# A change to a kernel

A Trainium2 kernel in raw Bass. Each change is traced through the code before it is run; then its result is given, and at the end why.

## The inputs

From the reference program:

~~~python
D_MODEL = 1024
BATCH = 1
SEQ = 512
DEPTH = 2
HEAD_DIM = 64
N_GROUP_HEADS = 4
GROUP_WIDTH = N_GROUP_HEADS * HEAD_DIM
N_MIXERS = 4
MIX_WIDTH = N_MIXERS * GROUP_WIDTH
ROPE_THETA = 500000.0
ROPE_FRACTION = 4
RMS_EPS = 1e-6
MOBA_BLOCK = 256
MOBA_TOPK = 3
MOBA_Q_CHUNK = 16
RWKV_DECAY_LORA = 64
RWKV_A_LORA = 64
RWKV_GATE_LORA = 128
RWKV_LN_EPS = 64e-5
RWKV_SPLITS = [GROUP_WIDTH, RWKV_DECAY_LORA, GROUP_WIDTH, GROUP_WIDTH, RWKV_A_LORA, RWKV_GATE_LORA]
RWKV_WIDTH = sum(RWKV_SPLITS)
SGU_CHUNK = 128
DIFF_QK_DIM = HEAD_DIM // 2
DIFF_Q_BLOCK = 128
DIFF_SUBLN_EPS = 1e-5
A_COLS = 3 * GROUP_WIDTH
B_COLS = RWKV_WIDTH
C_COLS = 2 * GROUP_WIDTH
D_COLS = 3 * GROUP_WIDTH
IN_WIDTH = A_COLS + B_COLS + C_COLS + D_COLS
N_EXPERT_GROUPS = 4
EXPERTS_PER_GROUP = 8
N_EXPERTS = N_EXPERT_GROUPS * EXPERTS_PER_GROUP
EXPERT_TOPK = 2
EXPERT_FF = D_MODEL // 2
MOE_ROW_BLOCK = 128
kernel_name = 'hybrid_moba_rwkv7_sgu_diffattn_hmoe'
~~~

The reference program's inputs, by name, type and shape:

~~~text
x: float32 [1, 512, 1024]
norm1_g: float32 [2, 1024]
w_in: float32 [2, 1024, 3072]
rwkv_mu: float32 [2, 1024]
rwkv_w0: float32 [2, 256]
rwkv_w2: float32 [2, 64, 256]
rwkv_a0: float32 [2, 256]
rwkv_a2: float32 [2, 64, 256]
rwkv_g2: float32 [2, 128, 256]
rwkv_kk: float32 [2, 256]
rwkv_ka: float32 [2, 256]
rwkv_rk: float32 [2, 4, 64]
rwkv_ln_g: float32 [2, 256]
rwkv_ln_b: float32 [2, 256]
sgu_ln_g: float32 [2, 256]
sgu_ln_b: float32 [2, 256]
sgu_w: float32 [2, 4, 128, 128]
sgu_b: float32 [2, 4, 128]
diff_lq1: float32 [2, 32]
diff_lk1: float32 [2, 32]
diff_lq2: float32 [2, 32]
diff_lk2: float32 [2, 32]
diff_subln_g: float32 [2, 64]
w_out: float32 [2, 1024, 1024]
norm2_g: float32 [2, 1024]
router_group_w: float32 [2, 1024, 4]
router_group_b: float32 [2, 4]
router_expert_w: float32 [2, 1024, 32]
router_expert_b: float32 [2, 32]
moe_w_gate: float32 [2, 32, 1024, 512]
moe_w_up: float32 [2, 32, 1024, 512]
moe_w_down: float32 [2, 32, 512, 1024]
final_g: float32 [1024]
~~~

## The kernel

This version passes the check below. Parts that the changes do not touch are left out, as marked.

~~~python
import math
from contextlib import ExitStack
import concourse.bass as bass
from concourse import mybir
import numpy as np
F32 = mybir.dt.float32
I32 = mybir.dt.int32
U8 = mybir.dt.uint8
ALU = mybir.AluOpType
ACT = mybir.ActivationFunctionType
AX = mybir.AxisListType
P = 128
SEQ, D, DEPTH = 512, 1024, 2
NT = SEQ // P
KD = D // P
HEADS, HD, GW = 4, 64, 256
NE, GROUPS, EPG, FF = 32, 4, 8, 512
KF = FF // P
CAP = 64
NOV = (2 * SEQ - NE) // CAP
ROWS = (NE + NOV) * CAP
ZB_N = 4
ZEROING = -(-(NE + NOV) // ZB_N) + -(-NOV // ZB_N)
NR = GROUPS + NE
BN = 512
NEG = -1.0e30
RMS_EPS, SUBLN_EPS, LN_EPS, RWKV_LN_EPS = 1e-6, 1e-5, 1e-5, 64e-5
LOG_DECAY = -math.exp(-0.5)
WARM = 24
UNITS_PER_STEP = [1] * 15 + [2, 1] * 3 + [1] * 12 + [0] * 2
LEVELS = [1, 2, 4, 8, 16, 32, 64]
def layout(fields):
    at, out = 0, {}
    for name, n in fields:
        out[name] = (at, n)
        at += n
    return out, at
CF, NCF = layout([("ident", P), ("causal", P), ("unit", 4 * P), ("head", P), ("ones", P),
                  ("cosA", NT * 8), ("sinA", NT * 8), ("cosD", NT * 4), ("sinD", NT * 4),
                  ("down4", GROUPS), ("down8", EPG), ("slot0", NE), ("hop", NE), ("blocks", NOV)])
PC, NPC = layout([("g1", KD), ("mu", 8), ("w0", 2), ("a0", 2), ("kk", 2), ("ka", 2), ("rk", 2),
                  ("lng", 2), ("lnb", 2), ("sgub", HEADS), ("g2", KD)])
PR, NPR = layout([("sgug", GW), ("sgub", GW), ("subln", HD), ("lq1", 32), ("lk1", 32), ("lq2", 32),
                  ("lk2", 32), ("lam", 1), ("oml", 1), ("rb", NR)])
def build(nc, x, w_in, w_out, pcol, prow, w2a2, g2, sguT, router, norm2_g, w_gate, w_up, w_down,
          final_g, cf, cm, out):
    ctx, of_layer = ExitStack(), ExitStack()
    with ctx:
        def sb(name, n, dt=F32):
            return ctx.enter_context(nc.sbuf_tensor(name, [P, n], dt))
        def view(t, lo, n, pat=None, **kw):
            v = t[:, lo:lo + n]
            return v.rearrange(pat, **kw) if pat else v
        sems = []
        def sem(name):
            sems.append(of_layer.enter_context(nc.semaphore(name)))
            return sems[-1]
        X = sb("X", NT * D)
        XNTb = sb("XNT", KD * SEQ)
        RING = sb("RING", 6 * 4096)
        TOK = sb("TOK", 4 * 2048)
        XSb = sb("XS", 8 * SEQ)
        SC = sb("SCAN", 4096)
# ... lines 64 to 67 left out
        OMU = sb("OMU", 8)
        OKA = sb("OKA", 2)
        RT = sb("ROUTER", KD * NR)
        SM = sb("SMALL", 300)
        IDX = sb("IDX", 8, I32)
        WT = sb("WT", 8)
        OVI = sb("OVI", NOV + 1, I32)
        PSALL = ctx.enter_context(nc.psum_tensor("banks", [P, 8 * BN], F32))
        PS = [PSALL[:, i * BN:(i + 1) * BN] for i in range(8)]
        def cst(name):
            lo, n = CF[name]
            return CFs[:, lo:lo + n]
        def pc(name, i):
            return PCs[:, PC[name][0] + i:PC[name][0] + i + 1]
        def pr(name):
            lo, n = PR[name]
            return PRs[:, lo:lo + n]
        X3 = X[:, :].rearrange("p (i d) -> p i d", i=NT)
        XNT = XNTb[:, :].rearrange("p (k t) -> p k t", k=KD)
        QKT = view(XNTb, 0, 2048, "p (j t) -> p j t", j=4)
        PB = view(XNTb, 2048, 2048, "p (b m t) -> p b m t", b=2, m=2)
        MT = view(XNTb, 0, 3072, "p (j t) -> p j t", j=6)
        SLOT = [RING[:, s * 4096:(s + 1) * 4096] for s in range(6)]
        SC0 = 3 * 4096
        XN = view(RING, SC0, 4096, "p (i d) -> p i d", i=NT)
        WORK = [view(RING, SC0 + 516 * i, 516) for i in range(7)]
        UB = view(RING, SC0, 4096, "p (u n) -> p u n", u=8)
        DB = view(RING, SC0 + 4096, 1024, "p (u n) -> p u n", u=8)
        EB = view(RING, SC0 + 5120, 1024, "p (u n) -> p u n", u=8)
        MB = view(RING, SC0 + 6144, 1024, "p (u n) -> p u n", u=8)
        FIN = [view(RING, SC0 + 6144 + 512 * i, 512) for i in range(2)]
        TT = view(RING, SC0 + 7168, 1536, "p (w m n) -> p w m n", w=3, m=4)
        ZB = view(RING, SC0 + 8704, 128)
        SA = view(RING, SC0 + 8832, 128)
        ST = view(RING, SC0 + 8960, 128)
        PT = view(RING, SC0 + 9088, 1024, "p (b t) -> p b t", b=2)
        Y = view(RING, SC0 + 10112, 1024, "p (c t) -> p c t", c=2)
        W2A2 = view(RING, SC0 + 11136, 256)
        G2 = view(RING, SC0 + 11392, 256)
        SGT = view(RING, SC0 + 11648, 512, "p (h t) -> p h t", h=HEADS)
        TK = [view(TOK, b * 2048, 2048, "p (i n) -> p i n", i=NT) for b in range(4)]
        QKV = {"A": TK[0], "D": TK[2]}
        BLOCK_TO = [TK[0], TK[1], TK[3], TK[2]]
        VAD, UV = TK[1], TK[3]
        XS = XSb[:, :].rearrange("p (g t) -> p g t", g=8)
        AR = view(SC, 0, 2048, "p (c m w t) -> p c m w t", c=2, m=4, w=2)
        BT = view(SC, 2048, 1024, "p (c t) -> p c t", c=2)
        KT = view(SC, 3072, 1024, "p (c t) -> p c t", c=2)
# ... lines 116 to 118 left out
        XR = view(TOK, 4096, 1024)
        XT = view(TOK, 6144, KD * P, "p (k s) -> p k s", k=KD)
        HS = view(XSb, 0, 256)
        HID = view(XSb, 256, 256)
        HT = view(XSb, 512, 256, "p (j s) -> p j s", j=2)
        YS = [view(XSb, 1280 + b * 512, 512) for b in range(2)]
        YG = [view(TOK, n * 1024, 1024) for n in range(8)]
        RW = view(XSb, 3328, 768)
        PICKS = view(XSb, 1024, (NT + 2) * NE)
        small_at = [0]
        def small(n):
            lo = small_at[0]
            small_at[0] += n
            assert small_at[0] <= 300
            return SM[:, lo:lo + n]
        ss1, rs1, ss2, rs2 = small(4), small(4), small(4), small(4)
        epend, enbeg, carry = small(8), small(8), small(8)
        nmx, sums, rsum = small(48), small(48), small(48)
        lamt, lamv = small(4), small(1)
        bnv, bns, srs = small(8), small(24), small(4)
        dss = small(16)
        xslots = nc.dram_tensor("x_slots", (ROWS, D), F32).ap()
        yslots = nc.dram_tensor("y_slots", (ROWS, D), F32).ap()
        xs_e = xslots.rearrange("(e s) d -> e s d", s=CAP)
        ys_e = yslots.rearrange("(e s) d -> e s d", s=CAP)
        def y_rows(e):
            return ys_e[bass.ds(e, 1)].rearrange("a s (n d) -> (a n) s d", n=2)
        xs_2 = xslots[0:NE * CAP].rearrange("(c s) d -> c s d", s=2 * CAP)
        wg_v = w_gate.rearrange("l e (p k) f -> (l e) p (k f)", p=P)
        wu_v = w_up.rearrange("l e (p k) f -> (l e) p (k f)", p=P)
        wd_v = w_down.rearrange("l e (k p) d -> (l e) p k d", p=P)
        const_in = ctx.enter_context(nc.semaphore("const_in"))
        x_in = ctx.enter_context(nc.semaphore("x_in"))
        first_norm = ctx.enter_context(nc.semaphore("first_norm"))
        slots_zeroed = ctx.enter_context(nc.semaphore("slots_zeroed"))
        zero_tile = ctx.enter_context(nc.semaphore("zero_tile"))
        masks_made = ctx.enter_context(nc.semaphore("masks_made"))
        scattered = ctx.enter_context(nc.semaphore("scattered"))
        gathered = [ctx.enter_context(nc.semaphore(f"gathered{n}")) for n in range(8)]
        with nc.Block() as block:
            @block.sync
            def _(sp):
                sp.dma_start(X3, x.rearrange("b (i p) d -> p (b i) d", p=P)).then_inc(x_in, 16)
                sp.dma_start(CFs[:, :], cf).then_inc(const_in, 16)
                sp.dma_start(SLOT[5][:, 0:14 * P], cm).then_inc(const_in, 16)
                sp.wait_ge(const_in, 32)
            @block.vector
            def _(dve):
                dve.wait_ge(const_in, 32)
                nc.vector.tensor_copy(CMs[:, :], SLOT[5][:, 0:14 * P]).then_inc(masks_made, 1)
                dve.wait_ge(first_norm, 4)
                nc.vector.tensor_scalar(rs1, ss1, 1.0 / D, RMS_EPS, ALU.mult, ALU.add).then_inc(first_norm, 1)
                dve.wait_ge(first_norm, 6)
                nc.vector.reciprocal(rs1, rs1).then_inc(first_norm, 1)
            @block.scalar
            def _(act):
                act.wait_ge(x_in, 16)
                for i in range(NT):
                    nc.scalar.activation(XNTb[:, i * D:(i + 1) * D], X3[:, i, :], ACT.Square,
                                         accum_out=ss1[:, i:i + 1]).then_inc(first_norm, 1)
                act.wait_ge(first_norm, 5)
                nc.scalar.activation(rs1, rs1, ACT.Sqrt).then_inc(first_norm, 1)
            @block.gpsimd
            def _(pool):
                nc.gpsimd.memset(XR, 0.0).then_inc(zero_tile, 1)
        params_in, pcol_in = sem("params_in"), sem("pcol_in")
        g2row_in = sem("g2row_in")
        slot_full = [sem(f"slot_full{s}") for s in range(6)]
        prep_done = sem("prep_done")
        n1_squares, n1_scaled = sem("n1_squares"), sem("n1_scaled")
        n1_turned = sem("n1_turned")
        n1_copied_a, n1_copied_v = sem("n1_copied_a"), sem("n1_copied_v")
        proj_ps, xs_scaled, xs_mixed, proj_copied = sem("proj_ps"), sem("xs_scaled"), sem("xs_mixed"), sem("proj_copied")
        lora_in = sem("lora_in")
        vec, gp, root_in, root_out = sem("vec"), sem("gp"), sem("root_in"), sem("root_out")
        cs_ready, exps_ready, scan_in, kk_sq = sem("cs_ready"), sem("exps_ready"), sem("scan_in"), sem("kk_sq")
        gelu_done, sgu_v, sgu_ps, sgu_w = sem("gelu_done"), sem("sgu_v"), sem("sgu_ps"), sem("sgu_w")
        roped = {m: sem(f"roped{m}") for m in "AD"}
        mix = {}
        for m in "AD":
            mix[m] = {n: sem(f"{n}{m}") for n in (
                "qk_ps", "qk_copied", "scores", "maxed", "exped", "probs", "pt_ps", "pt_copied", "o_ps", "o_done",
                "eye", "prod_ps", "prod_masked", "turn_ps", "turned", "m1_ps", "m1_copied",
                "de_ps", "de_merged", "z_ps", "z_copied", "sa_ps", "sa_copied", "y_ps", "y_copied", "s_ps", "s_done",
                "fin_in", "fin_ps", "fin_sq", "y_done") if (n, m) != ("probs", "A")}
        mixed_done, mt_ps, mt_a, mt_v = sem("mixed_done"), sem("mt_ps"), sem("mt_a"), sem("mt_v")
        res_ps, res_added = sem("res_ps"), sem("res_added")
        n2_squares, n2_scaled, n2_turned, n2_copied_a, n2_copied_v = (
            sem("n2_squares"), sem("n2_scaled"), sem("n2_turned"), sem("n2_copied_a"), sem("n2_copied_v"))
        logits, exp_in, exp_done, chosen, ranks, routed = sem("logits"), sem("exp_in"), sem("exp_done"), sem("chosen"), sem("ranks"), sem("routed")
        route_in, rt_scaled = sem("route_in"), sem("rt_scaled")
        xt_ps, xt_copied = sem("xt_ps"), sem("xt_copied")
        gate_ps, up_ps, gated, hidden = sem("gate_ps"), sem("up_ps"), sem("gated"), sem("hidden")
        ht_ps, ht_copied = sem("ht_ps"), sem("ht_copied")
        pe_passed = sem("pe_passed")
        y2_ps, y2_copied, y2_stored = sem("y2_ps"), sem("y2_copied"), [sem("y2_stored0"), sem("y2_stored1")]
        ov_in, ov_rows, ov_out, ov_st, ov_free, ov_end = (sem(f"ov_{n}") for n in ("in", "rows", "out", "st", "free", "end"))
        combined = sem("combined")
        rows_full, rows_sent = sem("rows_full"), sem("rows_sent")
        lam_in, sgu_done = sem("lam_in"), sem("sgu_done")
        PROJ = ([("b", g) for g in range(8)] + [("t", (0, 0))] + [("l", n) for n in range(6)]
                + [("n", c) for c in range(2)] + [("t", (0, i)) for i in range(1, NT)]
                + [("t", (b, i)) for b in range(1, 4) for i in range(NT)])
        LATE = PROJ.index(("t", (1, 1)))
        bank_of = [g % 8 if g < LATE else (0, 5)[g % 2] for g in range(len(PROJ))]
        def mixer_steps():
            steps = ([("P", q) for q in range(4)] + ["T"] + [("L", n) for n in range(1, 7)] + [(part, ch) for ch in range(4) for part in "ZBS"]
                     + ["F", "G"])
            rwkv = [(c, m, step) for c, m in ((0, "A"), (1, "D")) for step in steps]
            rwkv.remove((0, "A", "G"))
            units = [(m, u) for m in "AD" for u in range(18)]
            for g in range(LATE, len(PROJ)):
                yield "proj", (g,)
                for _ in range(4 if g == LATE else 1):
                    yield "rwkv", rwkv.pop(0)
                if PROJ[g] == ("t", (2, NT - 1)):
                    yield "sgu_in", ()
                if PROJ[g] == ("t", (3, 1)):
                    yield "sgu_out", ()
            for n, step in enumerate(rwkv):
                yield "rwkv", step
                for mu in [units.pop(0) for _ in range(UNITS_PER_STEP[n])]:
                    yield "attn", mu
        def run_mixers(**do):
            for kind, args in mixer_steps():
                if kind in do:
                    do[kind](*args)
        def copied(*group):
            return PROJ.index(group) - 7
        BLOCK_USED = [4, 8] + [PROJ.index(("t", (b, NT - 1))) + 1 for b in range(4)]
        MT_OF = {0: 0, 1: 1, 4: 2, 5: 3, 6: 4, 7: 5}
        unit_of = [(i, h) for i in range(NT) for h in range(HEADS)]
        with nc.Fori(0, DEPTH) as layer:
            with nc.Block() as block:
                @block.sync
                def _(sp):
                    one = bass.ds(layer, 1)
                    sp.dma_start(PCs[:, :], pcol[one].rearrange("a p n -> p (a n)")).then_inc(pcol_in, 16)
                    for n in range(6):
# ... lines 258 to 271 left out
                    def load(e, h, waits):
                        for m, v in enumerate((wg_v, wu_v, wd_v)):
                            s = (2 + 3 * h + m) % 6
                            sp.wait_ge(*waits[m])
                            src = v[bass.ds(layer * NE + e, 1)]
                            if m < 2:
                                sp.dma_start(SLOT[s], src.rearrange("a p n -> p (a n)")).then_inc(slot_full[s], 16)
                            else:
                                sp.dma_start(SLOT[s].rearrange("p (k d) -> p k d", k=KF),
                                             src.rearrange("a p k d -> p (a k) d")).then_inc(slot_full[s], 16)
# ... lines 282 to 284 left out
                    def load_rows(c):
                        sp.dma_start(XR, xs_2[bass.ds(c, 1)].rearrange("a s d -> s (a d)")).then_inc(rows_full, 16)
                    sp.wait_ge(rows_sent, 1)
                    load_rows(0)
                    with sp.Fori(1, NE // 2) as i:
                        sp.wait_ge(xt_ps, i)
                        load_rows(i)
                        for h in range(2):
                            e = 2 * i + h
                            load(e, h, [(gate_ps, e - 1), (up_ps, e - 1), (y2_ps, e - 1)])
                    sp.wait_ge(routed, 3)
                    nov = sp.value_load(OVI[0:1, NOV:NOV + 1], min_val=0, max_val=NOV)
                    sp.wait_ge(xt_ps, NE // 2)
                    sp.wait_ge(y2_ps, NE - 1)
                    sp.sem_inc(ov_free, 1)
                    with sp.If(nov > 0):
                        with sp.Fori(0, nov) as j:
                            e = sp.value_load(OVI[0:1, bass.ds(j, 1)], min_val=0, max_val=NE - 1)
                            w = layer * NE + e
                            sp.wait_ge(ov_free, j + 1)
                            sp.dma_start(XR[0:CAP, :], xs_e[bass.ds(j + NE, 1)].rearrange("a s d -> s (a d)")).then_inc(ov_rows, 16)
# ... lines 306 to 309 left out
                            sp.wait_ge(ov_out, j + 1)
                            sp.dma_start(y_rows(j + NE), YS[0]).then_inc(ov_st, 16)
                            sp.wait_ge(ov_st, 16 * (j + 1))
                            sp.sem_inc(ov_free, 1)
                    sp.sem_inc(ov_end, 1)
                @block.tensor
                def _(pe):
# ... lines 317 to 324 left out
                    def project(g):
# ... lines 326 to 352 left out
                        elif kind == "n":
                            pe.wait_ge(kk_sq, a + 1)
                            mm(bank[:, :], cst("head"), WORK[5 + a][:, 0:SEQ], start=True, stop=True).then_inc(proj_ps, 1)
                        else:
                            w, c = divmod(a, 2)
# ... lines 358 to 362 left out
                            if w == 0:
                                last = mm(bank[:, :], W2A2[0:64, cols], XS[0:64, 0, :], start=True, stop=True)
                            elif w == 1:
                                last = mm(bank[:, :], W2A2[64:128, cols], XS[64:128, 0, :], start=True, stop=True)
                            else:
                                pe.wait_ge(lora_in, 2)
                                last = mm(bank[:, :], G2[:, cols], XS[:, 5, :], start=True, stop=True)
                            last.then_inc(proj_ps, 1)
                    for g in range(LATE):
                        project(g)
                    def mix_positions():
                        pe.wait_ge(sgu_v, 1)
                        pe.wait_ge(sgu_w, 1)
                        for i in range(NT):
                            for h in range(HEADS):
                                last = mm(PS[6 + i // 2][:, (i % 2) * GW + h * HD:(i % 2) * GW + (h + 1) * HD],
                                          SGT[:, h, :], UV[:, i, GW + h * HD:GW + (h + 1) * HD], start=True, stop=True)
                        last.then_inc(sgu_ps, 1)
                    def rwkv(c, m, step):
# ... lines 382 to 385 left out
                        if step[0] == "P":
# ... lines 387 to 391 left out
                            for u in range(2 * step[1], 2 * step[1] + 2):
# ... lines 393 to 396 left out
                                ar = head(AR[:, c, ch, :, :], j).rearrange("p w t -> p (w t)")
                                mm(bank[:, 0:256], head(BT[:, c, t], j), ar, start=True, stop=True)
                                mm(bank[:, 256:512], head(KT[:, c, t], j), ar, start=True, stop=True).then_inc(s["prod_ps"], 1)
                            for j in range(2 if step[1] == 3 else 0):
                                for ch in range(4):
                                    last = mm(PS[3 + j][:, ch * P:(ch + 1) * P], head(AR[:, c, ch, 0, :], j),
                                              head(BT[:, c, ch * P:(ch + 1) * P], j), start=True, stop=True)
                                last.then_inc(s["prod_ps"], 1)
                        elif step == "T":
# ... lines 406 to 410 left out
                        elif step[0] == "L":
                            n = step[1]
                            for q in range(2):
# ... lines 414 to 418 left out
                                for w in range(4):
                                    u = 4 * q + w
                                    last = mm(PS[1 + q][:, w * P:(w + 1) * P], UB[:, u, 0:P], DB[:, u, :], start=True, stop=True)
                                last.then_inc(s["m1_ps"], 1)
                            for q in range(2):
                                pe.wait_ge(s["m1_copied"], 2 * (n - 1) + q + 1)
                                for side in range(2):
# ... lines 426 to 431 left out
                                    for w in range(4):
                                        u = 4 * q + w
                                        if side == 0:
                                            last = mm(PS[3][:, w * P:(w + 1) * P], EB[:, u, :], MB[:, u, :], start=True, stop=True)
                                        else:
                                            last = mm(PS[4][:, w * P:(w + 1) * P], MB[:, u, :], EB[:, u, :], start=True, stop=True)
                                    last.then_inc(s["de_ps"], 1)
                        elif step[0] == "Z":
# ... lines 440 to 446 left out
                            if ch:
                                last = mm(PS[1][:, 0:P], AR[:, c, ch, 0, :], ST, start=False, stop=True)
                            last.then_inc(s["z_ps"], 1)
                        elif step[0] == "B":
                            ch = step[1]
                            pe.wait_ge(s["z_copied"], ch + 1)
                            for j in range(2):
                                last = mm(PS[2][:, hc(j)], EB[:, 2 * ch + j, :], ZB[:, hc(j)], start=True, stop=True)
                            last.then_inc(s["sa_ps"], 1)
                        elif step[0] == "S":
                            ch = step[1]
                            pe.wait_ge(s["sa_copied"], ch + 1)
                            if ch < 3:
                                mm(PS[4][:, 0:P], TT[:, 0, ch, :], SA, start=True, stop=False)
                                last = mm(PS[4][:, 0:P], TT[:, 1, ch, :], TT[:, 2, ch, :], start=False, stop=True)
                                last.then_inc(s["s_ps"], 1)
                            if ch:
                                pe.wait_ge(s["y_copied"], ch)
                            for j in range(2):
                                u, o = 2 * ch + j, PS[3][j * HD:(j + 1) * HD, 0:P]
                                mm(o, SA[:, hc(j)], UB[:, u, 128:256], start=True, stop=False)
                                last = mm(o, v(ch, j), UB[:, u, 384:512], start=False, stop=(ch == 0))
                            if ch:
                                last = mm(PS[3][:, 0:P], ST, AR[:, c, ch, 1, :], start=False, stop=True)
                            last.then_inc(s["y_ps"], 1)
                        elif step == "F":
                            pe.wait_ge(s["y_copied"], 4)
                            mm(PS[1][:, :], cst("head"), Y[:, c, :], start=True, stop=True).then_inc(s["fin_ps"], 1)
                            pe.wait_ge(s["fin_in"], 1)
                            mm(PS[2][:, :], cst("head"), FIN[0], start=True, stop=True).then_inc(s["fin_ps"], 1)
                            pe.wait_ge(s["fin_sq"], 1)
                            mm(PS[3][:, :], cst("head"), FIN[1], start=True, stop=True).then_inc(s["fin_ps"], 1)
                    def attn(m, u):
                        s, nm = mix[m], 2 if m == "D" else 1
# ... lines 481 to 491 left out
                        if u < 16:
                            i, h = unit_of[u]
                            w = (i + 1) * P
                            for a in range(nm):
# ... lines 496 to 502 left out
                                bank = PS[5 + n % 2]
                                mm(bank[:, 0:w], QKT[rows, h // 2, i * P:w], QKT[rows, 2 + h // 2, 0:w], start=True, stop=False)
                                mm(bank[:, i * P:w], ident, cst("causal"), start=False, stop=True).then_inc(s["scores"], 1)
                        if 1 <= u <= 16:
                            i, h = unit_of[u - 1]
# ... lines 508 to 527 left out
                    def turn_outputs(j, bank, src, t):
                        for i in range(NT):
                            last = tr(PS[bank][:, i * P:(i + 1) * P], src[:, i, t * P:(t + 1) * P], ident)
                        last.then_inc(mt_ps, 1)
# ... lines 532 to 535 left out
                    def turn_x(i):
                        pe.wait_ge(res_added, 5 + i)
                        if i >= 2:
                            pe.wait_ge(n2_copied_a, i - 1)
                            pe.wait_ge(n2_copied_v, i - 1)
                        for k in range(KD):
                            last = tr(PS[2 * (i % 2) + k // 4][:, (k % 4) * P:(k % 4 + 1) * P], X3[:, i, k * P:(k + 1) * P], ident)
                        last.then_inc(n2_turned, 1)
                    def route_logits(i):
                        rw = RT[:, :].rearrange("p (k n) -> p k n", k=KD)
                        pe.wait_ge(n2_copied_a, i + 1)
                        pe.wait_ge(n2_copied_v, i + 1)
                        pe.wait_ge(rt_scaled, 1)
                        for k in range(KD):
                            last = mm(PS[4][:, i * NR:(i + 1) * NR], X2T[:, i, k, :], rw[:, k, :], start=(k == 0), stop=(k == KD - 1))
                        last.then_inc(logits, 1)
# ... lines 552 to 578 left out
                    for b in range(NT):
                        lo = b + 1 if b else 0
                        mm(PS[2][:, lo * NE:(NT + 1) * NE], cst("ones"), PICKS[:, (lo - b) * NE:(NT + 1 - b) * NE], start=(b == 0), stop=False)
                    mm(PS[2][:, 0:(NT + 1) * NE], before_me, PICKS[:, NE:], start=False, stop=True).then_inc(ranks, 1)
                    for n in range(WARM):
                        mm(PS[5][:, :], ident, XNT[:, n % KD, :], start=True, stop=True)
                    def turn_rows(n, done):
                        rows = XR[0:n, :].rearrange("s (p k) -> s p k", k=KD)
                        for k in range(KD):
                            last = tr(PS[k // 4][:, (k % 4) * P:(k % 4) * P + n], rows[:, :, k], ident[0:n, 0:n])
                        last.then_inc(done, 1)
                    def gate_or_up(w, bank, h):
                        w = w.rearrange("p (k n) -> p k n", k=KD)
                        for k in range(KD):
                            for f in range(2):
                                last = mm(bank[f * CAP:(f + 1) * CAP, 0:256], XT[:, k, h * CAP:(h + 1) * CAP], w[:, k, f * 256:(f + 1) * 256],
                                          start=(k == 0), stop=(k == KD - 1))
                        return last
                    def turn_hidden(done):
                        for j in range(2):
                            last = tr(PS[4][:, j * P:(j + 1) * P], HID[:, j * P:(j + 1) * P], ident)
                        last.then_inc(done, 1)
                    def down(w):
                        w = w.rearrange("p (k d) -> p k d", k=KF)
                        for k in range(KF):
                            f, j = divmod(k, 2)
                            for n in range(2):
                                last = mm(PS[5][n * CAP:(n + 1) * CAP, :], HT[:, j, f * CAP:(f + 1) * CAP], w[:, k, n * BN:(n + 1) * BN],
                                          start=(k == 0), stop=(k == KF - 1))
                        return last
                    full0 = (3, 3, 2, 0, 0, 0)
                    def weights(m, i, h):
                        slot = (2 + 3 * h + m) % 6
                        pe.wait_ge(slot_full[slot], 16 * (i + full0[slot] + 1))
                        return SLOT[slot]
                    def expert(i, h, last=False):
                        e = 2 * i + h
                        if h == 0:
                            pe.wait_ge(xt_copied, i + 1)
                        gate_or_up(weights(0, i, h), PS[2], h).then_inc(gate_ps, 1)
                        gate_or_up(weights(1, i, h), PS[3], h).then_inc(up_ps, 1)
                        if h == 1 and not last:
                            pe.wait_ge(rows_full, 16 * (i + 2))
                            pe.sem_inc(pe_passed, 1)
                            turn_rows(P, xt_ps)
                        pe.wait_ge(hidden, e + 1)
                        turn_hidden(ht_ps)
                        pe.wait_ge(y2_copied, e + 1)
                        pe.wait_ge(ht_copied, e + 1)
                        down(weights(2, i, h)).then_inc(y2_ps, 1)
                    pe.wait_ge(route_in, 1)
                    pe.wait_ge(rows_full, 16)
                    turn_rows(P, xt_ps)
                    with pe.Fori(0, NE // 2 - 1) as i:
                        for h in range(2):
                            expert(i, h)
                    expert(NE // 2 - 1, 0)
                    expert(NE // 2 - 1, 1, last=True)
                    nov = pe.value_load(OVI[0:1, NOV:NOV + 1], min_val=0, max_val=NOV)
                    with pe.If(nov > 0):
                        pe.wait_ge(y2_copied, NE + 1)
                        with pe.Fori(0, nov) as j:
                            pe.wait_ge(ov_rows, 16 * (j + 1))
                            pe.sem_inc(pe_passed, 1)
                            turn_rows(CAP, xt_ps)
                            pe.wait_ge(xt_copied, NE // 2 + 1 + j)
# ... lines 645 to 649 left out
                            pe.wait_ge(ht_copied, NE + 1 + j)
                            down(SLOT[4]).then_inc(y2_ps, 1)
                    pe.nop()
                @block.scalar
                def _(act):
                    ac = nc.scalar.activation
                    roots = [0]
                    def root(t):
                        roots[0] += 1
                        act.wait_ge(root_in, roots[0])
                        ac(t, t, ACT.Sqrt).then_inc(root_out, 1)
# ... lines 661 to 666 left out
                    for g in range(8):
                        act.wait_ge(proj_ps, g + 1)
                        ac(XS[:, g, :], PS[g][:, :], ACT.Copy, scale=OMU[:, g:g + 1]).then_inc(xs_scaled, 1)
                        if g == 0:
                            with act.If(layer < 1):
                                act.wait_ge(zero_tile, 1)
                                for rows, first in ((xs_e, 0), (ys_e, NE)):
                                    for e in range(first, NE + NOV, ZB_N):
                                        n = min(ZB_N, NE + NOV - e)
                                        act.dma_start(rows[e:e + n, :, :].rearrange("e s d -> s e d"),
# ... lines 677 to 702 left out
                    def decays(c):
                        act.wait_ge(cs_ready, c + 1)
                        if c:
                            act.wait_ge(scan_in, 1)
                        ac(WORK[4], WORK[0], ACT.Exp).then_inc(exps_ready, 1)
                        ac(WORK[2], WORK[0], ACT.Exp, scale=-1.0).then_inc(exps_ready, 1)
# ... lines 709 to 714 left out
                    def gelus():
                        act.wait_ge(lam_in, 1)
                        ac(lamt[:, 0:2], lamt[:, 0:2], ACT.Exp).then_inc(lam_in, 1)
                        act.wait_ge(proj_copied, copied("t", (2, NT - 1)))
                        for t in range(2):
                            ac(UV[:, 2 * t:2 * t + 2, :], UV[:, 2 * t:2 * t + 2, :], ACT.Gelu).then_inc(gelu_done, 1)
                        root(srs)
# ... lines 722 to 771 left out
                                act.wait_ge(s["o_ps"], u - 2)
                            ac(PT[:, (u - 1) % 2, 0:w], PS[7][:, 0:w], ACT.Copy).then_inc(s["pt_copied"], 1)
                    run_mixers(proj=take, rwkv=rwkv, attn=attn, sgu_in=gelus)
                    for j in range(4):
                        act.wait_ge(mt_ps, j + 1)
                        ac(MT[:, j, :], PS[1 + j][:, :], ACT.Copy).then_inc(mt_a, 1)
                    root(dss)
                    def copy_x(i):
                        act.wait_ge(n2_turned, i + 1)
                        ac(X2T[:, i, 0:4, :].rearrange("p k t -> p (k t)"), PS[2 * (i % 2)][:, :], ACT.Copy).then_inc(n2_copied_a, 1)
                    for i in range(NT):
                        act.wait_ge(res_added, 5 + i)
                        ac(TOK[:, i * D:(i + 1) * D], X3[:, i, :], ACT.Square, accum_out=ss2[:, i:i + 1]).then_inc(n2_squares, 1)
                        if i:
                            copy_x(i - 1)
                        root(rs2[:, i:i + 1])
                    copy_x(NT - 1)
                    act.wait_ge(exp_in, 1)
                    ac(RW[:, 640:640 + 16], RW[:, 640:640 + 16], ACT.Exp).then_inc(exp_done, 1)
                    act.wait_ge(exp_in, 2)
                    ac(RW[:, 656:660], RW[:, 656:660], ACT.Exp).then_inc(exp_done, 1)
                    with act.Fori(0, NE // 2) as i:
                        for h in range(2):
                            e = 2 * i + h
                            act.wait_ge(gate_ps, e + 1)
                            ac(HS, PS[2][:, 0:256], ACT.Silu).then_inc(gated, 1)
                            act.wait_ge(y2_copied, e + 2)
                            act.dma_start(y_rows(e), YS[h]).then_inc(y2_stored[h], 16)
                    nov = act.value_load(OVI[0:1, NOV:NOV + 1], min_val=0, max_val=NOV)
                    with act.If(nov > 0):
                        with act.Fori(0, nov) as j:
                            act.wait_ge(gate_ps, NE + 1 + j)
                            ac(HS, PS[2][:, 0:256], ACT.Silu).then_inc(gated, 1)
                    for i in range(NT):
                        act.wait_ge(combined, 2 * i + 2)
                        ac(XNTb[:, i * D:(i + 1) * D], X3[:, i, :], ACT.Square, accum_out=ss1[:, i:i + 1]).then_inc(n1_squares, 1)
                    root(rs1)
                @block.vector
                def _(dve):
                    V = nc.vector
                    count, roots = [0], [0]
                    def link(ins):
                        count[0] += 1
                        ins.then_inc(vec, 1)
                        dve.wait_ge(vec, count[0])
                    def root(out, ss, scale, eps):
                        V.tensor_scalar(out, ss, scale, eps, ALU.mult, ALU.add).then_inc(root_in, 1)
                        roots[0] += 1
                        dve.wait_ge(root_out, roots[0])
                    def rstd(out, ss, scale, eps):
                        root(out, ss, scale, eps)
                        link(V.reciprocal(out, out))
                    for i in range(NT):
                        V.tensor_scalar(XN[:, i, :], X3[:, i, :], rs1[:, i:i + 1], None, ALU.mult).then_inc(n1_scaled, 1)
# ... lines 826 to 888 left out
                    def gate_u():
                        dve.wait_ge(sgu_ps, 1)
                        for h in range(HEADS):
                            for t in range(2):
                                ps = PS[6 + t][:, :].rearrange("p (i n) -> p i n", i=2)[:, :, h * HD:(h + 1) * HD]
                                u = UV[:, 2 * t:2 * t + 2, h * HD:(h + 1) * HD]
                                link(V.scalar_tensor_tensor(u, ps, pc("sgub", h), u, ALU.add, ALU.mult))
                        dve.sem_inc(sgu_done, 1)
                    def finish(c, m, part):
                        y = Y[:, c, :]
# ... lines 899 to 907 left out
                        else:
                            link(V.tensor_tensor(y, y, XS[:, (0, 5)[c], :], ALU.mult))
                            dve.sem_inc(mix[m]["y_done"], 1)
                    def rwkv(c, m, step):
                        s = mix[m]
# ... lines 913 to 954 left out
                        elif step == "F":
# ... lines 956 to 965 left out
                            root(FIN[1], PS[3][:, :], 1.0 / HD, RWKV_LN_EPS)
                            dve.sem_inc(s["fin_in"], 1)
                        elif step == "G":
                            for part in range(5):
                                finish(c, m, part)
                    def attn(m, u):
# ... lines 972 to 985 left out
                        if u < 16:
                            i, h = unit_of[u]
                            w = (i + 1) * P
                            for a in range(nm):
                                n = nm * u + a
                                dve.wait_ge(s["scores"], n + 1)
                                V.tensor_reduce(nmx[:, base + n:base + n + 1], PS[5 + n % 2][:, 0:w], AX.X, ALU.max, negate=True).then_inc(s["maxed"], 1)
                        if u >= 2:
                            n = u - 2
# ... lines 995 to 1013 left out
                    for i in range(NT):
                        link(V.tensor_tensor(o[:, i], o[:, i], pr("subln")[:, None, :].to_broadcast([P, HEADS, HD]), ALU.mult))
                    dve.sem_inc(mixed_done, 1)
                    for j in range(4, 6):
                        dve.wait_ge(mt_ps, j + 1)
                        V.tensor_copy(MT[:, j, :], PS[1 + j][:, :]).then_inc(mt_v, 1)
                    def copy_x(i):
                        dve.wait_ge(n2_turned, i + 1)
                        V.tensor_copy(X2T[:, i, 4:8, :].rearrange("p k t -> p (k t)"), PS[2 * (i % 2) + 1][:, :]).then_inc(n2_copied_v, 1)
                    def scale_x(i):
                        V.scalar_tensor_tensor(XN2[:, i, :], X3[:, i, :], rs2[:, i:i + 1], G2ROW, ALU.mult, ALU.mult).then_inc(n2_scaled, 1)
# ... lines 1025 to 1044 left out
                    L = rv(0, NT * NR).rearrange("p (i n) -> p i n", i=NT)
# ... lines 1046 to 1048 left out
                    def first_max(vals, n, down, top, hot):
                        t3 = top[:, :, None]
                        wide = [P, NT, n]
                        link(V.tensor_reduce(top, vals, AX.X, ALU.max))
                        link(V.tensor_tensor(hot, vals, t3.to_broadcast(wide), ALU.is_equal))
                        link(V.tensor_tensor(hot, hot, down[:, None, :].to_broadcast(wide), ALU.mult))
                        link(V.tensor_reduce(rv(760, 4), hot, AX.X, ALU.max))
                        link(V.tensor_tensor(hot, hot, rv(760, 4)[:, :, None].to_broadcast(wide), ALU.is_equal))
# ... lines 1057 to 1097 left out
                    wide = [P, NT, NE]
                    link(V.tensor_scalar(sl, rk, CAP - 0.5, None, ALU.is_ge))
                    link(V.tensor_tensor(sl, sl, hop[:, None, :].to_broadcast(wide), ALU.mult))
                    link(V.tensor_tensor(sl, sl, rk, ALU.add))
                    link(V.tensor_tensor(sl, sl, cst("slot0")[:, None, :].to_broadcast(wide), ALU.add))
                    for j, o in enumerate((rv(396, 128), rv(164, 128))):
                        link(V.tensor_tensor(o, o, rv(0, 128), ALU.mult))
                        link(V.tensor_reduce(rv(144 + 4 * j, 4), o.rearrange("p (i e) -> p i e", i=NT), AX.X, ALU.add))
                        V.tensor_copy(IDX[:, 4 * j:4 * j + 4], rv(144 + 4 * j, 4)).then_inc(routed, 1)
                    dve.sem_inc(route_in, 1)
                    cmp = XSb[:, 0:NOV * NE].rearrange("p (b e) -> p b e", b=NOV)
                    link(V.tensor_tensor(cmp, ends[:, None, :].to_broadcast([P, NOV, NE]),
                                         cst("blocks")[:, :, None].to_broadcast([P, NOV, NE]), ALU.is_le))
                    link(V.tensor_reduce(rv(620, NOV), cmp, AX.X, ALU.add))
                    link(V.tensor_copy(OVI[:, 0:NOV], rv(620, NOV)))
                    link(V.tensor_copy(OVI[:, NOV:NOV + 1], ends[:, NE - 1:NE]))
                    dve.sem_inc(routed, 1)
                    def copy_rows(n, done):
                        V.tensor_copy(XT[:, :, 0:n], PSALL[:, 0:2 * BN].rearrange("p (k s) -> p k s", k=KD)[:, :, 0:n]).then_inc(done, 1)
                    def hide(done):
                        V.tensor_tensor(HID, HS, PS[3][:, 0:256], ALU.mult).then_inc(done, 1)
                    def copy_hidden(done):
                        V.tensor_copy(HT.rearrange("p j s -> p (j s)"), PS[4][:, 0:256]).then_inc(done, 1)
                    dve.wait_ge(xt_ps, 1)
                    copy_rows(P, xt_copied)
                    dve.sem_inc(y2_copied, 1)
                    for h in range(2):
                        dve.sem_inc(y2_stored[h], 16)
                    def expert(i, h, last=False):
                        e = 2 * i + h
                        dve.wait_ge(gated, e + 1)
                        dve.wait_ge(up_ps, e + 1)
                        hide(hidden)
                        dve.wait_ge(ht_ps, e + 1)
                        copy_hidden(ht_copied)
                        if h == 1 and not last:
                            dve.wait_ge(xt_ps, i + 2)
                            copy_rows(P, xt_copied)
                        dve.wait_ge(y2_ps, e + 1)
                        dve.wait_ge(y2_stored[h], 16 * (i + 1))
                        V.tensor_copy(YS[h], PS[5][:, :]).then_inc(y2_copied, 1)
                    with dve.Fori(0, NE // 2 - 1) as i:
                        for h in range(2):
                            expert(i, h)
                    expert(NE // 2 - 1, 0)
                    expert(NE // 2 - 1, 1, last=True)
                    nov = dve.value_load(OVI[0:1, NOV:NOV + 1], min_val=0, max_val=NOV)
                    with dve.If(nov > 0):
                        dve.wait_ge(y2_stored[0], 16 * (NE // 2 + 1))
                        with dve.Fori(0, nov) as j:
                            dve.wait_ge(xt_ps, NE // 2 + 1 + j)
                            copy_rows(CAP, xt_copied)
                            dve.wait_ge(gated, NE + 1 + j)
                            dve.wait_ge(up_ps, NE + 1 + j)
                            hide(hidden)
                            dve.wait_ge(ht_ps, NE + 1 + j)
                            copy_hidden(ht_copied)
                            dve.wait_ge(y2_ps, NE + 1 + j)
                            V.tensor_copy(YS[0], PS[5][:, :]).then_inc(ov_out, 1)
                    for n in range(8):
                        i, j = divmod(n, 2)
                        dve.wait_ge(gathered[n], 16 * (layer + 1))
                        ins = V.scalar_tensor_tensor(X3[:, i, :], YG[n], WT[:, n:n + 1], X3[:, i, :], ALU.mult, ALU.add)
                        ins.then_inc(combined, 1)
                        dve.wait_ge(combined, n + 1)
                    dve.wait_ge(n1_squares, 4)
                    rstd(rs1, ss1, 1.0 / D, RMS_EPS)
                @block.gpsimd
                def _(pool):
                    G = nc.gpsimd
                    done = [0]
                    def link(ins):
                        done[0] += 1
                        ins.then_inc(gp, 1)
                        pool.wait_ge(gp, done[0])
                    def rope(m, scratch, heads, half):
                        t = QKV[m].rearrange("p i (g n) -> p i g n", g=heads)
                        a1, a2 = t[:, :, :, 0:half], t[:, :, :, half:2 * half]
                        shp = [P, NT, heads, half]
                        cos, sin = (cst(f + m).rearrange("p (i n) -> p i n", i=NT)[:, :, None, :].to_broadcast(shp) for f in ("cos", "sin"))
                        w = [view(RING, scratch + q * 256, 256, "p (i g n) -> p i g n", i=NT, g=heads) for q in range(4)]
                        G.tensor_tensor(w[0], a1, cos, ALU.mult)
                        G.tensor_tensor(w[1], a2, sin, ALU.mult)
                        G.tensor_tensor(w[2], a2, cos, ALU.mult)
                        link(G.tensor_tensor(w[3], a1, sin, ALU.mult))
                        G.tensor_tensor(a1, w[0], w[1], ALU.subtract).then_inc(roped[m], 1)
                        G.tensor_tensor(a2, w[2], w[3], ALU.add).then_inc(roped[m], 1)
                    pool.wait_ge(proj_copied, copied("t", (0, NT - 1)))
                    rope("A", SC0 + 10112, 8, 8)
                    eye = cst("ident")[:, None, :].to_broadcast([P, 8, P])
                    for buf in (DB, EB):
                        G.tensor_copy(buf, eye).then_inc(mix["A"]["eye"], 1)
                    pool.wait_ge(proj_copied, copied("t", (3, NT - 1)))
                    pool.wait_ge(sgu_ps, 1)
                    rope("D", SC0 + 11136, 16, 4)
                    pool.wait_ge(mix["A"]["y_ps"], 4)
                    for buf in (DB, EB):
                        G.tensor_copy(buf, eye).then_inc(mix["D"]["eye"], 1)
                    pool.wait_ge(n2_scaled, 4)
                    pool.wait_ge(slots_zeroed, 16 * ZEROING)
                    for n in range(8):
                        j, i = divmod(n, NT)
                        pool.wait_ge(routed, j + 1)
                        pool.indirect_dma_start(xslots[:, :], bass.IndirectOffsetOnAxis(ap=IDX[:, 4 * j + i:4 * j + i + 1], axis=0),
                                                XN2[:, i, :], None).then_inc(scattered, 16)
                    pool.wait_ge(scattered, 128 * (layer + 1))
                    pool.sem_inc(rows_sent, 1)
                    for h in range(2):
                        pool.wait_ge(y2_stored[h], 16 * (NE // 2 + 1))
                    pool.wait_ge(xt_copied, NE // 2)
                    pool.wait_ge(ov_end, 1)
                    for n in range(8):
                        i, j = divmod(n, 2)
                        pool.indirect_dma_start(YG[n], None, yslots[:, :],
                                                bass.IndirectOffsetOnAxis(ap=IDX[:, 4 * j + i:4 * j + i + 1], axis=0)).then_inc(gathered[n], 16)
            lo, hi = min(s.num for s in sems), max(s.num for s in sems)
            nc.all_engine_barrier(sems_to_clear=range(lo, hi + 1))
        of_layer.close()
        fin_in, fin_done, fin_out = (ctx.enter_context(nc.semaphore(n)) for n in ("fin_g", "fin_done", "fin_out"))
        OUTB = view(TOK, 0, 4096, "p (i d) -> p i d", i=NT)
        with nc.Block() as block:
            @block.sync
            def _(sp):
                sp.dma_start(G2ROW, final_g.rearrange("(a n) -> a n", a=1).to_broadcast([P, D])).then_inc(fin_in, 16)
                for i in range(NT):
                    sp.wait_ge(fin_done, i + 1)
                    sp.dma_start(out[0, i * P:(i + 1) * P, :], OUTB[:, i, :]).then_inc(fin_out, 16)
                sp.wait_ge(fin_out, 16 * NT)
            @block.vector
            def _(dve):
                dve.wait_ge(fin_in, 16)
                for i in range(NT):
                    nc.vector.scalar_tensor_tensor(OUTB[:, i, :], X3[:, i, :], rs1[:, i:i + 1], G2ROW, ALU.mult, ALU.mult).then_inc(fin_done, 1)
def constants():
    t = np.arange(P)
    cf = np.zeros((P, NCF), np.float32)
    def put(name, a):
        lo, n = CF[name]
        cf[:, lo:lo + n] = a
    before, upto = t[:, None] < t[None, :], t[:, None] <= t[None, :]
# ... lines 1238 to 1259 left out
def kernel(x, norm1_g, w_in, rwkv_mu, rwkv_w0, rwkv_w2, rwkv_a0, rwkv_a2, rwkv_g2, rwkv_kk, rwkv_ka, rwkv_rk,
           rwkv_ln_g, rwkv_ln_b, sgu_ln_g, sgu_ln_b, sgu_w, sgu_b, diff_lq1, diff_lk1, diff_lq2, diff_lk2,
           diff_subln_g, w_out, norm2_g, router_group_w, router_group_b, router_expert_w, router_expert_b,
           moe_w_gate, moe_w_up, moe_w_down, final_g):
    import concourse.bacc as bacc
    from concourse.bass_utils import run_bass_kernel_spmd
    L = DEPTH
# ... lines 1267 to 1275 left out
    def slots(w, cols):
        parts = [np.asarray(w)[:, :, c].reshape(L, KD, P, len(c)).transpose(0, 2, 1, 3).reshape(L, P, -1) for c in cols]
        return np.ascontiguousarray(np.stack(parts, 1))
    def per_channel(a, n):
        return np.asarray(a).reshape(L, n, P).transpose(0, 2, 1)
# ... lines 1281 to 1298 left out
    arrays = {k: np.ascontiguousarray(v) for k, v in arrays.items()}
    nc = bacc.Bacc("TRN2", target_bir_lowering=False, num_devices=1)
    args = [nc.dram_tensor(f"in_{k}", a.shape, mybir.dt.from_np(a.dtype), kind="ExternalInput").ap() for k, a in arrays.items()]
    out = nc.dram_tensor("out_dram", (1, SEQ, D), F32, kind="ExternalOutput").ap()
# ... lines 1303 to 1306 left out
~~~

## The check

Each version is built for the chip and then run in the instruction-level simulator with its race detector on. The run must end, and the outputs must be finite and agree with the reference within bounds. A version can fail by a data race, a semaphore race, a deadlock, NaN or inf, wrong values, a read of memory that it has not written, or a refusal by the build. The simulator fills memory that was never written with NaN and refuses most reads of bytes that still belong to an earlier tile.

## Change 1, to the kernel above

~~~diff
--- before.py
+++ after.py
@@ -795,8 +795,6 @@
                             e = 2 * i + h
                             act.wait_ge(gate_ps, e + 1)
                             ac(HS, PS[2][:, 0:256], ACT.Silu).then_inc(gated, 1)
-                            act.wait_ge(y2_copied, e + 2)
-                            act.dma_start(y_rows(e), YS[h]).then_inc(y2_stored[h], 16)
                     nov = act.value_load(OVI[0:1, NOV:NOV + 1], min_val=0, max_val=NOV)
                     with act.If(nov > 0):
                         with act.Fori(0, nov) as j:
@@ -1121,9 +1119,7 @@
                     dve.wait_ge(xt_ps, 1)
                     copy_rows(P, xt_copied)
                     dve.sem_inc(y2_copied, 1)
-                    for h in range(2):
-                        dve.sem_inc(y2_stored[h], 16)
-                    def expert(i, h, last=False):
+                    def expert(i, h, first=False, last=False):
                         e = 2 * i + h
                         dve.wait_ge(gated, e + 1)
                         dve.wait_ge(up_ps, e + 1)
@@ -1134,16 +1130,19 @@
                             dve.wait_ge(xt_ps, i + 2)
                             copy_rows(P, xt_copied)
                         dve.wait_ge(y2_ps, e + 1)
-                        dve.wait_ge(y2_stored[h], 16 * (i + 1))
+                        if not first:
+                            dve.wait_ge(y2_stored[h], 16 * i)
                         V.tensor_copy(YS[h], PS[5][:, :]).then_inc(y2_copied, 1)
-                    with dve.Fori(0, NE // 2 - 1) as i:
+                    for h in range(2):
+                        expert(0, h, first=True)
+                    with dve.Fori(1, NE // 2 - 1) as i:
                         for h in range(2):
                             expert(i, h)
                     expert(NE // 2 - 1, 0)
                     expert(NE // 2 - 1, 1, last=True)
                     nov = dve.value_load(OVI[0:1, NOV:NOV + 1], min_val=0, max_val=NOV)
                     with dve.If(nov > 0):
-                        dve.wait_ge(y2_stored[0], 16 * (NE // 2 + 1))
+                        dve.wait_ge(y2_stored[0], 16 * (NE // 2))
                         with dve.Fori(0, nov) as j:
                             dve.wait_ge(xt_ps, NE // 2 + 1 + j)
                             copy_rows(CAP, xt_copied)
@@ -1202,8 +1201,12 @@
                                                 XN2[:, i, :], None).then_inc(scattered, 16)
                     pool.wait_ge(scattered, 128 * (layer + 1))
                     pool.sem_inc(rows_sent, 1)
+                    with pool.Fori(0, NE // 2) as i:
+                        for h in range(2):
+                            pool.wait_ge(y2_copied, 2 * i + h + 2)
+                            pool.dma_start(y_rows(2 * i + h), YS[h]).then_inc(y2_stored[h], 16)
                     for h in range(2):
-                        pool.wait_ge(y2_stored[h], 16 * (NE // 2 + 1))
+                        pool.wait_ge(y2_stored[h], 16 * (NE // 2))
                     pool.wait_ge(xt_copied, NE // 2)
                     pool.wait_ge(ov_end, 1)
                     for n in range(8):
~~~

### Trace

1. The diff, hunk by hunk.
 - ACT expert loop: the `y2_copied, e + 2` wait and the `y_rows(e)` store from `YS[h]` (incrementing `y2_stored[h]`) are removed.
 - DVE preamble: the two `dve.sem_inc(y2_stored[h], 16)` are removed; `expert` gains `first`.
 - DVE `expert`: the wait on `y2_stored[h]` changes from 16*(i+1) to 16*i and is skipped when `first`. Trip 0 is peeled; the Fori runs from 1 to NE//2 - 1.
 - DVE overflow: the wait on `y2_stored[0]` changes from 16*17 to 16*16.
 - Pool: a loop of 16 trips times 2 halves waits on `y2_copied` and stores `YS[h]`; its closing waits become 16*16.

2. Counts of `y2_copied`. DVE does `dve.sem_inc(y2_copied, 1)`, then one increment per expert copy. The copy of expert e brings it to e+2. Pool waits for 2*i + h + 2: trip 0 gives 2 and 3, trip 7 gives 16 and 17, trip 15 gives 32 and 33. After expert 31 the value is 33 = NE+1. Each store therefore starts only after its own copy has completed, since the increment is attached to the `tensor_copy`. PE's `pe.wait_ge(y2_copied, e + 1)` and its overflow wait for NE+1 = 33 see the same series as before.

3. Counts of `y2_stored[h]`. Only Pool's stores raise it in the printed lines now, 16 each. For i=0 DVE does not wait; `YS[h]` has no earlier store in this layer. For i=1 it waits for 16: store 0 of that half has landed. For i=8 it waits for 128, stores 0 to 7. For i=15, run through `expert(NE // 2 - 1, h)`, it waits for 240, stores 0 to 14. The total is 16*16 = 256, matching Pool's closing wait and DVE's overflow wait. The old totals carried a bias of 16, which has left every threshold.

4. Can two stores share one semaphore in flight, so that a partial count passes a wait? The Trainium skill's DMA page warns that an intermediate value, or two DMAs in flight on one semaphore, does not show which bytes landed. Store i of half h needs copy e, which follows DVE's wait for 16*i on that same semaphore. So store i-1 is complete before store i can issue. The two halves have separate semaphores. The warning is met.

5. Does the peel run the same trips? `expert(0,0)` and `expert(0,1)` wait for `gated` 1 and 2, `up_ps` 1 and 2, `ht_ps` 1 and 2; with h=1 it waits for `xt_ps` 2 and copies rows, making `xt_copied` 2. The Fori covers i=1..14, and 15 is peeled as before. That is 32 experts in all, and 1+15 row copies, so Pool's `xt_copied, NE // 2` is reached. `expert` calls no `link`, so the Python-side `count` is unchanged by tracing the body twice.

6. The wait removed from ACT did more than guard the store: `y2_copied, e + 2` also showed that `hide` of expert e had read `HS`. Does ACT's next Silu now overwrite `HS` too early? Silu of e+1 waits for `gate_ps` at e+2. PE reaches that gate only after expert e's `pe.wait_ge(hidden, e + 1)`, and `hidden` is raised by the `V.tensor_tensor(HID, HS, ...)` itself. Thus the read of `HS` precedes PE's gate of e+1, which precedes ACT's write. The same chain holds from expert 31 to the overflow: PE has passed `hidden` 32 before it can work on an overflow gate, and ACT waits for `gate_ps` NE+1.

7. Bank 2: PE's gate of e+1 against ACT's read for e. `hide` waits for `gated` e+1, then raises `hidden`, which PE awaits before the next gate. Bank 2 remains ordered without ACT's removed wait. Bank 5 is read only by the DVE copy, and `y2_copied, e + 1` still guards its next write.

8. ACT's `act.value_load(OVI...)` has no wait on `routed`. Did the removed wait supply its order? DVE writes `OVI` under `link`, hence completed, before `copy_rows(P, xt_copied)`. PE awaits `xt_copied` 1 before its first gate, and ACT awaits `gate_ps`. The write is therefore before ACT's load through PE.

9. ACT's later writes: the squares into `XNTb` wait for `combined`, which follows DVE's `gathered` waits, which follow Pool's gathers, which follow all stores and `ov_end`. The wait that went away is covered there.

10. Could Pool's new place make a cycle? Pool raises `rows_sent` before the loop, so SP's `load_rows(0)` can start. Expert 0 on DVE needs no store. Pool then stores 0 and 1, which releases DVE's trip 1. Pool needs only DVE's copies; DVE needs Pool's previous store of that half. ACT no longer waits on DVE copies. SP's overflow ends in `ov_end`, which Pool awaits only after the loop; DVE's overflow needs `y2_stored[0]` 256, reached by that loop. No cycle closes.

11. The new operands: `YS[h]` is fp32 SBUF [128, 512]; `y_rows` gives fp32 DRAM [2, 64, 512], the same 65536 elements as on ACT. No PSUM is involved, no cast and no transpose. The DMA page lists direct DMAs from GpSimd as SWDGE, and SP already uses `bass.ds` with a loop register. Each store needs few descriptors, about one 2 KiB row per partition, and only one per half is outstanding. Contention with DVE's two-port mode delays descriptor generation but orders nothing differently.

12. Memory neighbours. `YS` covers XSb 1280..2303; `HS`, `HID`, `HT` end at 768, `PICKS` at 1216, and `RW` starts at 3328. The overflow reuses `YS[0]` after DVE's wait for 256. Stores write yslots rows of experts 0..31; the zeroing of ys starts at NE, so the regions are disjoint. The gathers wait for 256 on both halves, then `ov_end`. `YG` overlays XR and XT; expert 31's store follows its down product, so PE's regular reads are over, and `ov_end` still covers overflow.

13. Layer end. Both `y2_stored` semaphores are waited to their full 256 by Pool before the barrier clears them; `y2_copied`'s 33rd increment is awaited by Pool. Layer 1 starts from zero again, and layer 0's gathers are awaited by DVE before the barrier, ahead of layer 1's stores. Lines 282 to 284, 306 to 309 and 645 to 649 are left out; nothing printed suggests another user of `y2_stored`.

14. Weighing: no fault is found. The riskiest place is the wait lost on ACT, where Silu could overrun `HS`; `pe.wait_ge(hidden, e + 1)` before the next gate closes it. For the moved store, the DVE wait for 16*i closes the reuse of `YS[h]`. The remaining doubt is the build's treatment of the register-addressed store on Pool. The forecast is that the version should pass.

Verdict before the run: it passes the check (chance of passing: 90 in 100).

### Result

The version deadlocked.

~~~text
DeadlockException: Deadlock detected!
simulate(): machine quiescent with 11 timeline(s) still parked — deadlock:
  The program has branches, so an instruction said to be still to come may never run.
  Core 0: PL is stuck at I-3964 (DMACopy, kernel.py:1207): it waits for descriptor-ring space: Sem241 is 112 and must be >= 368.
  Core 0: SP is stuck at I-239 (DMACopy, kernel.py:280): y2_ps (Sem238) is 18 and must be >= 19. PE I-1972 (Matmult, kernel.py:606) adds 1 on each pass of its loop, and PE is stuck in that loop at I-1960; 4 more instructions would add to it.
  Core 0: ACT is stuck at I-2759 (Activation, kernel.py:797): gate_ps (Sem231) is 19 and must be >= 20. PE I-1935 (Matmult, kernel.py:594) adds 1 on each pass of its loop, and PE is stuck in that loop at I-1960; 4 more instructions would add to it.
  Core 0: DVE is stuck at I-3790 (TensorCopy, kernel.py:1135): y2_stored1 (Sem241) is 112 and must be >= 128. PL I-3964 (DMACopy, kernel.py:1207) adds 16 on each pass of its loop, and PL is stuck in that loop at I-3964.
  Core 0: PE is stuck at I-1960
~~~

## Trying a fix

The message stops Pool's own store at line 1207: its wait for ring space wants Sem241, which DVE's line names as `y2_stored1`, at 368, and it holds 112. Seven stores have landed there, 7*16 = 112. One layer raises it by 16*16 = 256, and 256 + 112 = 368. So this is likely layer 1, trip 7, h=1: the descriptor ring's count runs on across layers, while `nc.all_engine_barrier(sems_to_clear=...)` has zeroed the semaphore. DVE then waits at 128; PE, ACT and SP follow. Moving the store to `pool.dma_start` set it off, because `y2_stored` comes from `sem`. A repair can keep these two semaphores outside the cleared range and add the layer's base to each wait, as `scattered` and `gathered` already do. Moving the stores back would undo the change.

~~~diff
--- before.py
+++ after.py
@@ -156,4 +156,5 @@
         scattered = ctx.enter_context(nc.semaphore("scattered"))
         gathered = [ctx.enter_context(nc.semaphore(f"gathered{n}")) for n in range(8)]
+        y2_stored = [ctx.enter_context(nc.semaphore(f"y2_stored{h}")) for h in range(2)]
         with nc.Block() as block:
             @block.sync
@@ -212,5 +213,5 @@
         ht_ps, ht_copied = sem("ht_ps"), sem("ht_copied")
         pe_passed = sem("pe_passed")
-        y2_ps, y2_copied, y2_stored = sem("y2_ps"), sem("y2_copied"), [sem("y2_stored0"), sem("y2_stored1")]
+        y2_ps, y2_copied = sem("y2_ps"), sem("y2_copied")
         ov_in, ov_rows, ov_out, ov_st, ov_free, ov_end = (sem(f"ov_{n}") for n in ("in", "rows", "out", "st", "free", "end"))
         combined = sem("combined")
@@ -1132,5 +1133,5 @@
                         dve.wait_ge(y2_ps, e + 1)
                         if not first:
-                            dve.wait_ge(y2_stored[h], 16 * i)
+                            dve.wait_ge(y2_stored[h], 16 * (layer * (NE // 2) + i))
                         V.tensor_copy(YS[h], PS[5][:, :]).then_inc(y2_copied, 1)
                     for h in range(2):
@@ -1143,5 +1144,5 @@
                     nov = dve.value_load(OVI[0:1, NOV:NOV + 1], min_val=0, max_val=NOV)
                     with dve.If(nov > 0):
-                        dve.wait_ge(y2_stored[0], 16 * (NE // 2))
+                        dve.wait_ge(y2_stored[0], 16 * (NE // 2) * (layer + 1))
                         with dve.Fori(0, nov) as j:
                             dve.wait_ge(xt_ps, NE // 2 + 1 + j)
@@ -1207,5 +1208,5 @@
                             pool.dma_start(y_rows(2 * i + h), YS[h]).then_inc(y2_stored[h], 16)
                     for h in range(2):
-                        pool.wait_ge(y2_stored[h], 16 * (NE // 2))
+                        pool.wait_ge(y2_stored[h], 16 * (NE // 2) * (layer + 1))
                     pool.wait_ge(xt_copied, NE // 2)
                     pool.wait_ge(ov_end, 1)
~~~

Both semaphores now run 0 to 256 in layer 0 and on to 512 in layer 1, so the ring's 368 is reached when that layer's store 6 of half 1 lands. DVE's trip i waits for 256*layer + 16*i, and both closing waits are 256 and then 512. The number of semaphores is unchanged. The risks are the wait made of two loop registers, a left-out line that uses `y2_stored`, and another ring wait that this one hid; all look small. Chance of passing: 88 in 100.

The patched version passed the check.

The pass confirms that completion semaphores kept across layers, with waits rebased by 256 per layer, end the deadlock; the patched version was not run on a chip. It cures the mismatch and adds no order: within a layer each wait asks for the same stores. The stores stay on Pool, and nothing of the change is given up. No other printed place needs mending. No run tested the rebased waits apart from the move to `ctx`. Why the ring has to wait for space at that store stays open.

## Why change 1 failed

A count kept beside a semaphore stays valid only while nothing clears the semaphore. Pool's descriptor ring keeps such a count over both layers, while `nc.all_engine_barrier(sems_to_clear=range(lo, hi + 1))` zeroes everything taken from `sem(...)`.

Before the change ACT issued these stores, and the Trainium skill's DMA page gives HWDGE no SBUF descriptor ring, so clearing `y2_stored` did no harm. Whether a chip would stall is unclear.

The trace in hindsight. Step 13 went wrong at "Layer 1 starts from zero again". Its premise is true: "Both `y2_stored` semaphores are waited to their full 256 by Pool before the barrier clears them". The semaphore does restart at zero, but the ring's count does not; the step assumed that nothing else counted the semaphore. Step 10's "Pool needs only DVE's copies" is false too, since a Pool store also needs ring space. Step 11 named SWDGE and stopped at "few descriptors", without asking what releases the ring's entries.

The printed code held the clue. The other Pool DMAs signal `scattered` and `gathered`, both taken from `ctx`, never cleared, and awaited at `128 * (layer + 1)` and `16 * (layer + 1)`. Of the printed Pool DMAs, the moved store alone signalled a semaphore from `sem(...)`; the patched version gives it the same treatment as the others. The counts in steps 2 to 5 hold within one layer.

To carry over. When a DMA moves from the ACT or SP queue to Pool inside a loop that clears semaphores, check whether its completion semaphore is cleared between trips, and compare it with those that the existing Pool DMAs signal.
